# A change to a kernel

A Trainium2 kernel in raw Bass. Each change is traced through the code before it is run; then its result is given, and at the end why.

## The inputs

From the reference program:

~~~python
D_MODEL = 1024
BATCH = 1
SEQ = 512
DEPTH = 1
DEC_BATCH = 8
DEC_SEQ = 4
PAST_LEN = 1024
PAGE_SIZE = 128
NSA_HEADS = 8
NSA_KV = 2
HEAD_DIM = 64
NSA_GROUP = NSA_HEADS // NSA_KV
NSA_W = NSA_HEADS * HEAD_DIM
CMP_STRIDE = 16
CMP_LEN = 2 * CMP_STRIDE
CMP_HID = 128
SEL_BLK = 64
SEL_TOPK = 16
WINDOW = 512
Q_BLOCK = 64
ROPE_THETA = 500000.0
ROPE_DIM = HEAD_DIM // 4
HG_HEADS = 4
HG_DK = 128
HG_DV = 128
HG_W = HG_HEADS * HG_DV
HG_CHUNK = 32
MIX_W = NSA_W + HG_W
MEM_LEN = 256
CA_HEADS = 4
CA_HD = D_MODEL // CA_HEADS
FFN_HID = -(-8 * D_MODEL // (3 * 256)) * 256
IN_SIZES = [NSA_W, 3 * NSA_HEADS] + [NSA_KV * HEAD_DIM] * 6 + [HG_W] * 4
N_IN = sum(IN_SIZES)
EPS = 1e-6
FORCE_SCORE = 1e4
NEG = -1e30
kernel_name = "hymba_nsa_hgrn2_decoder_step"
~~~

## The kernel

This version passes the check below. Parts that the changes do not touch are left out, as marked.

~~~python
from contextlib import ExitStack
import numpy as np
import concourse.bass as bass
from concourse import mybir
F32 = mybir.dt.float32
F32R = mybir.dt.float32r
I32 = mybir.dt.int32
ALU = mybir.AluOpType
ACT = mybir.ActivationFunctionType
AX = mybir.AxisListType.X
P = 128
DM = 1024
KT = DM // P
SEQ = 512
DB, DS = 8, 4
NSMP = DB * DS
TOK = SEQ + NSMP
HALF = TOK // 2
QT = SEQ // P
# ... lines 20 to 22 left out
NH, NG, HD = 8, 2, 64
NR = NH // NG
GW = NG * HD
# ... lines 26 to 28 left out
WIN = 512
CHID = 128
HH, HK = 4, 128
# ... lines 32 to 36 left out
NEG = -1e30
SCALE = HD ** -0.5
CSCALE = CD ** -0.5
CSEG = PAST // STR
NCB = CSEG - 1
PSEG = SEQ // STR
NPB = PSEG - 1
C_Q, C_G, C_CK, C_SK, C_WK, C_HQ, C_HF, C_HI, C_HG = 0, 512, 536, 792, 1048, 1304, 1816, 2328, 2840
# ... lines 45 to 47 left out
RAWS, XKS = 4, 4
ROWV = 88
V_MIX, V_CA, V_MEM, V_FFN, V_FIN, V_NSA, V_HG, V_LB, V_PEK, V_PEV = 0, 8, 16, 24, 32, 40, 44, 48, 56, 72
def constants():
    f = np.float32
    rows = np.arange(P)
# ... lines 54 to 82 left out
    parts["jidx"] = np.tile(np.arange(16), (P, 1))
# ... lines 84 to 90 left out
        n += v.shape[1]
        cols.append(v.astype(f))
# ... lines 93 to 98 stand in the diff
def plan():
    ring, last, chunks = [], {}, []
    splits, free, signalled = [], [], [0]
    def item(*n):
        ring.append(n)
# ... lines 104 to 106 left out
        last[n] = len(ring) - 1
# ... lines 108 to 138 left out
    for kv in range(2):
        chunk("w1", kv)
    def tiles(x):
# ... lines 142 to 156 left out
    heads = [(i, g, r) for i in range(QT) for g in range(NG) for r in range(NR)]
# ... lines 158 to 160 left out
    for n in range(len(heads)):
        if n % 8 == 0:
            item("PTc", n // 8)
# ... lines 164 to 178 stand in the diff
    item("A", 0, 0)
    item("A", 0, 1)
# ... lines 181 to 185 left out
        half(c, 1, key=(c, "s"))
# ... lines 187 to 257 left out
    item("sum", 3)
    for tt in range(QT + 1):
# ... lines 260 to 270 stand in the diff
def bc(ap, axis, n):
    ap = ap.unsqueeze(axis)
    shape = list(ap.shape)
    shape[axis] = n
    return ap.broadcast_to(shape)
def build(nc, a, out, cat):
    ring, hold, chunk_last, chunks, splits, split_free, raws, heads = plan()
    ctx = ExitStack()
    with ctx:
        sems = {}
        def sem(name):
            if name not in sems:
                sems[name] = ctx.enter_context(nc.semaphore(name))
            return sems[name]
        base = {}
        def sb(name, cols):
            base[name] = nc.sbuf_base
            return ctx.enter_context(nc.sbuf_tensor(name, [P, cols], F32))
        RING = [ctx.enter_context(nc.psum_tensor(f"ring{k}", [P, 1024], F32)) for k in range(3)]
        HOLD = ctx.enter_context(nc.psum_tensor("hold", [P, 1024], F32))
        psum_full = sem("psum_full")
        psum_free = [sem(f"psum_free{k}") for k in range(3)]
        hold_full, hold_free = sem("hold_full"), sem("hold_free")
        X = sb("x_res", KT * TOK)[:, :].rearrange("p (k t) -> p k t", k=KT)
# ... lines 295 to 297 left out
        CST = sb("cst", sum(n for _, n in cat.values()))
        GV = sb("vectors", ROWV)
        ones = sb("ones", P)
        small = sb("small", 512)
        PGID = ctx.enter_context(nc.sbuf_tensor("page_of_partition", [P, DB], I32))
        PGROW = ctx.enter_context(nc.sbuf_tensor("page_rows", [P, DB], I32))
        RSTD = sb("rstd", TOK)
        MEAN = sb("mean_square", TOK)
        def cst(name):
            at, n = cat[name]
            return CST[:, at:at + n]
        ident = cst("ident")
# ... lines 310 to 313 left out
        def take(phase, n, first=None):
            at = top.get(phase, 0) if first is None else first
            top[phase] = at + n
            assert top[phase] <= ARENA, (phase, top[phase])
            return A[:, at:at + n]
# ... lines 319 to 323 left out
        qT = take("nsa", NR * TOK).rearrange("p (r t) -> p r t", r=NR)
        qrT = take("nsa", NR * TOK).rearrange("p (r t) -> p r t", r=NR)
        kT = take("nsa", 2 * TOK).rearrange("p (s t) -> p s t", s=2)
        vtok = take("nsa", 5 * 2 * GW).rearrange("p (t s d) -> p t s d", t=5, s=2)
        qbd = take("nsa", 512).rearrange("p (k n) -> p k n", k=2)
        gates = take("nsa", 5 * 24).rearrange("p (t n) -> p t n", t=5)
        gsmp = take("nsa", 6).rearrange("p (r n) -> p r n", r=2)
# ... lines 331 to 339 stand in the diff
        vc = take("nsa", 9 * GW).rearrange("p (b n) -> p b n", b=9)
        w2 = take("nsa", 2 * HD).rearrange("p (k n) -> p k n", k=2)
        T0 = top["nsa"]
# ... lines 343 to 351 left out
        cP = take("nsa", 992)
        PTc = qT.rearrange("p r t -> p (r t)")[:, 0:2 * 1024].rearrange("p (s n) -> p s n", s=2)
# ... lines 354 to 364 stand in the diff
                      for n in (TOK // 2, TOK // 4, SEQ // 8, SEQ // 16, SEQ // 32, SEQ // 64, SEQ // 128)]
# ... lines 366 to 369 left out
        T[0] = hF
        AP_ = take("hg", HH * SEQ).rearrange("p (h t) -> p h t", h=HH)
        AS_ = take("hg", HH * NSMP).rearrange("p (h t) -> p h t", h=HH)
# ... lines 373 to 388 left out
        mkT = take("ca", 2048, lo_at + HH * TOK).rearrange("p (k n) -> p k n", k=KT)
# ... lines 390 to 396 stand in the diff
            return nc.alloc_sbuf_tensor_at(name, [P, n], F32R, offset=at)[:, :]
        HIDH, HIDL = [rounded(n, base["arena"] + 4 * FT * TOK * x, FT * TOK).rearrange("p (k t) -> p k t", k=FT)
# ... lines 399 to 408 left out
        NTS = [None, KX[:, :, 0:TOK]]
# ... lines 410 to 417 stand in the diff
        msc = small[:, 184:186]
# ... lines 419 to 423 left out
        def wsl(name):
# ... lines 425 to 432 stand in the diff
            return XKP if CGROUPS[x][1] == 2 else (XKA, XKB)[CGROUPS[x][1]]
        def cross_in(kind, b):
            x = [load[:2] for load in CLOADS].index((kind, b))
            k = CLOADS[x][2]
            return RC[k], cload[k], 16 * sum(load[2] == k for load in CLOADS[:x + 1])
# ... lines 438 to 459 stand in the diff
        BY_ROWS, KH = ("cmp", "sel", "win", "q0", "q1", "hi0", "hi1", "wk", "wv"), KT // 2
# ... lines 461 to 469 left out
        def half_of(T, x, kk=KT, cols=P):
            return T[:, x % 2, 0:kk * cols].rearrange("p (k n) -> p k n", k=kk)
        def split_slot_free(e, x):
            if x < 2:
                return
            kind, what = split_free[x - 2]
# ... lines 476 to 479 left out
        class SplitsLo:
            def __init__(self, e, ops, first):
                self.e, self.ops, self.x = e, ops, first
            def upto(self, x):
                while self.x <= x:
                    w, kk, cols, _, _ = split_view(list(splits)[self.x])
# ... lines 486 to 492 left out
        def full(e, key):
            e.wait_ge(psum_full, ring[key] + 1)
        def evac(e, key):
            e.wait_ge(psum_free[ring[key] % 3], ring[key] // 3 + 1)
        def slot(key):
            return RING[ring[key] % 3]
        def freed(key):
            return psum_free[ring[key] % 3]
        block = ctx.enter_context(nc.Block())
        @block.tensor
        def _(pe):
            mm, tr = nc.tensor.matmul, nc.tensor.transpose
            def open_item(key):
                i = ring[key]
                if i >= 3:
                    pe.wait_ge(psum_free[i % 3], i // 3)
                return RING[i % 3]
            def open_hold(key):
                if hold[key]:
                    pe.wait_ge(hold_free, hold[key])
                return HOLD
# ... lines 514 to 627 left out
                    last.then_inc(psum_full, 1)
# ... lines 629 to 635 stand in the diff
                    last = tr(ps[:, j * rows:(j + 1) * rows], raw[0:rows, j * GW:(j + 1) * GW],
# ... lines 637 to 730 left out
            def weigh(n):
# ... lines 732 to 741 left out
                for s in range(2):
                    for k in range(i + 1):
                        at = (s * (i + 1) + k) * P
                        last = mm(o[:, 1 + s], PTb[:, n % 2, at:at + P], vtok[:, k, s, g * HD:(g + 1) * HD],
# ... lines 746 to 751 stand in the diff
            for n in range(len(heads)):
# ... lines 753 to 759 left out
                    last.then_inc(psum_full, 1)
# ... lines 761 to 804 stand in the diff
                    last = tr(ps[:, j * P:(j + 1) * P], sS[:, j * P:(j + 1) * P], ident)
                last.then_inc(psum_full, 1)
                ps = open_item(("sPT", rd, 1))
# ... lines 808 to 838 stand in the diff
            SMP_AT = (0, HH * NSMP, HH * NSMP + HH * NSMP // 2)
# ... lines 840 to 991 left out
            def sample_scores(x):
                if x == 0:
                    pe.wait_ge(sem("cross_diag"), 1)
                    open_hold(("cS",))
                for u in range(2):
                    evac(pe, ("cx", x, u))
                for kk in range(2):
                    for q in range(4):
                        at = (2 * (q % 2) + kk) * MEM
                        last = mm(HOLD[32 * q:32 * q + 32, 0:MEM], qbc[:, 2 * (x % 4) + kk, 2 * q + x // 4, :],
                                  KT4[2 * (x % 2) + q // 2][:, at:at + MEM], start=(x == 0 and kk == 0),
                                  stop=(x == 7 and kk == 1))
                last.then_inc(hold_full if x == 7 else sem("cross_keys_used"), 1)
# ... lines 1005 to 1140 left out
        def p4(ps, cols=256):
            return ps[:, 0:4 * cols].rearrange("p (t n) -> p t n", t=4)
        @block.scalar
        def _(act):
            fn = nc.scalar.activation
            step = Steps(act, "act_step")
            COPY, EXP = ACT.Copy, ACT.Exp
# ... lines 1148 to 1150 left out
            def copy_out(key, out_, in_):
                full(act, key)
                fn(out_, in_, COPY).then_inc(freed(key), 1)
# ... lines 1154 to 1259 left out
                key = ("xk", kv, group_tiles(kv, g4)[j])
# ... lines 1261 to 1304 left out
            def exps(n):
                i, g, r = heads[n]
                act.wait_ge(sem("row_max"), n + 1)
                ps, L = slot(("S", n)), (i + 1) * P
                for s in range(2):
                    at = (g * NR + r) * 3 + 1 + s
                    ins = fn(Pb[:, n % 2, s * 512:s * 512 + L], ps[:, s * 512:s * 512 + L], EXP,
                             bias=snm[:, 2 * (n % 2) + s:2 * (n % 2) + s + 1], scale=SCALE,
                             accum_out=DEN[:, i, at:at + 1])
# ... lines 1314 to 1319 left out
            for n in range(len(heads)):
# ... lines 1321 to 1323 left out
                w = 2 * (i + 1) * P
# ... lines 1325 to 1350 stand in the diff
                key = ("hf", h)
                full(act, key)
                fn(two(hK[:, h, :]), halves(slot(key)), EXP, scale=-1.0).then_inc(freed(key), 1)
# ... lines 1354 to 1548 left out
        def _(dve):
# ... lines 1550 to 1661 left out
                dve.sem_inc(sem("q_diag"), 1)
# ... lines 1663 to 1719 left out
            def row_max(n):
                i = heads[n][0]
                key = ("S", n)
                full(dve, key)
                s2 = slot(key)[:, :].rearrange("p (s n) -> p s n", s=2)
                diag = s2[:, :, i * P:(i + 1) * P]
                step(tt_(diag, diag, bc(cst("causal"), 1, 2), ALU.add))
                mx = smx[:, 2 * (n % 2):2 * (n % 2) + 2]
                step(v.tensor_reduce(mx, s2[:, :, 0:(i + 1) * P], AX, ALU.max))
                if n >= 2:
                    evac(dve, ("S", n - 2))
                ts(snm[:, 2 * (n % 2):2 * (n % 2) + 2], mx, -SCALE, None, ALU.mult).then_inc(sem("row_max"), 1)
            def mix_branches(i, g):
                dve.wait_ge(hold_full, hold[("o", i, g)] + 1)
                evac(dve, ("S", i * 8 + g * 4 + 3))
                step(v.reciprocal(rc12, DEN[:, i, g * 12:(g + 1) * 12]))
                step(tt_(rc12, rc12, gates[:, i, g * 12:(g + 1) * 12], ALU.mult))
                tt_(osum.rearrange("p (n d) -> p n d", n=12), HOLD[:, 0:768].rearrange("p (n d) -> p n d", n=12),
                    bc(rc12, 2, HD), ALU.mult).then_inc(hold_free, 1)
# ... lines 1739 to 1766 stand in the diff
                                ALU.add).then_inc(freed(key), 1)
                evac(dve, key)
# ... lines 1769 to 1803 stand in the diff
                step(v.tensor_reduce(o2, acc.rearrange("p b d -> p d b"), AX, ALU.add))
                step(ts(o2[:, 0:HD], o2[:, 0:HD], cst("isg")[:, 0:1], None, ALU.mult))
# ... lines 1806 to 1811 stand in the diff
            for n, tl in ((P, slice(0, QT)), (NSMP, slice(QT, QT + 1))):
# ... lines 1813 to 1838 left out
            def total(L):
                _, _, pairs, _ = spans(L)
# ... lines 1841 to 1858 left out
            def take_scores(L):
# ... lines 1860 to 1862 left out
                acc = past(AP_.rearrange("p h t -> p (h t)"), L).rearrange("p (x k) n -> p x k n", x=HH * QT)
# ... lines 1864 to 2103 left out
            for tt in range(1, QT, 2):
                key = ("y", tt)
                full(dve, key)
                ts(ymid[:, tt, :], slot(key)[:, :], rs5[:, tt:tt + 1], None, ALU.mult).then_inc(freed(key), 1)
        @block.gpsimd
        def _(pool):
            g = nc.gpsimd
            g.memset(ss, 0.0).then_inc(sem("sums_cleared"), 1)
            g.memset(ones[:, :], 1.0).then_inc(sem("ones"), 1)
            gather_list = [k for k in raws if gathered_tile(k)]
# ... lines 2114 to 2128 stand in the diff
            g.memset(qtok[:, QT, :], 0.0).then_inc(sem("cleared"), 1)
            g.memset(ksw[:, QT, :, :].rearrange("p s d -> p (s d)"), 0.0).then_inc(sem("cleared"), 1)
            pool.wait_ge(sem("pages_in"), 16 * NPAGE)
            pool.wait_ge(sem("cst_in"), 16)
            g.tensor_scalar(PGROW[:, :], PGID[:, :], float(PROWS), cst("page_row"), ALU.mult,
                            ALU.add).then_inc(sem("page_rows"), 1)
# ... lines 2135 to 2175 left out
            pool.wait_ge(sem("cmp_rows_out"), 32)
            pool.sem_inc(sem("t_stored"), 1)
            gather(16 - (RAWS - 1))
            pool.wait_ge(hold_full, hold[("h", 1, 0)] + 1)
            g.memset(qr0[HD:P], 0.0).then_inc(sem("q_padded"), 1)
            pool.wait_ge(sem("q0_copied"), 1)
# ... lines 2182 to 2193 stand in the diff
                    pool.wait_ge(hold_full, hold[("dSs", h - 2)] + 1)
                g.tensor_tensor(Vbd[0:NSMP, h % 2, :].rearrange("p (b e) -> p b e", b=DB),
# ... lines 2196 to 2206 left out
            for n in range(2):
                for b in range(DB):
                    rows = (WIN - DS) * GW
                    src = a["cache_win_" + "kv"[n]].rearrange("l b t g d -> (l b) (t g d)")[b, DS * GW:WIN * GW]
# ... lines 2211 to 2252 left out
        def _(sp):
            def cols(name, at, n):
                return a[name][0, :, at:at + n].rearrange("(k p) n -> p k n", p=P)
            src = {("cmp",): cols("w_in", C_CK, 256), ("sel",): cols("w_in", C_SK, 256),
# ... lines 2257 to 2274 left out
            def weights(name):
                n = chunks[name]
                if n >= WRING:
                    before_ = order[n - WRING]
                    if before_ in chunk_last:
                        sp.wait_ge(psum_full, chunk_last[before_] + 1)
                    else:
                        sp.wait_ge(sem("weights_lo"), max(x for name_, x in splits.items() if name_[:-1] == before_) + 1)
                s = src[name]
# ... lines 2284 to 2303 stand in the diff
                    sp.dma_start(XST[0:NSMP, QT, :], a["x_sample"].rearrange("b t n -> (b t) n")).then_inc(
                        sem(f"x_in{QT}"), 16)
                    sp.dma_start(CST[:, 0:P], a["tables"][:, 0:P]).then_inc(sem("ident_in"), 16)
            for name, at, rows in (("norm_mix", V_MIX, 8), ("norm_ca", V_CA, 8), ("norm_mem", V_MEM, 8),
                                   ("norm_ffn", V_FFN, 8), ("nsa_out_norm", V_NSA, 4), ("hg_out_norm", V_HG, 4)):
                sp.dma_start(VECS[at:at + rows, :], a[name][0].rearrange("(k p) -> k p", p=P)).then_inc(sem("vec_in"), 16)
            sp.dma_start(VECS[V_FIN:V_FIN + 8, :], a["final_norm"].rearrange("(k p) -> k p", p=P)).then_inc(sem("vec_in"), 16)
            sp.dma_start(VECS[V_LB:V_LB + 8, :], a["hg_lb_logits"].rearrange("l (k p) -> (l k) p", p=P)).then_inc(
                sem("vec_in"), 16)
            for n in range(2):
                sp.dma_start(VECS[V_PEK + 16 * n:V_PEK + 16 * n + 16, :], a["cmp_pe_" + "kv"[n]][0].rearrange(
                    "(k t) d -> k (t d)", t=2)).then_inc(sem("vec_in"), 16)
                sp.dma_start(w2[:, n, :], a["cmp_w2_" + "kv"[n]][0]).then_inc(sem("w2_in"), 16)
            weights(order[0])
            sp.dma_start(CST[:, P:], a["tables"][:, P:]).then_inc(sem("cst_in"), 16)
            weights(order[1])
            for n in range(NPAGE):
                sp.dma_start(PGID[n * PROWS:(n + 1) * PROWS, :],
                             bc(a["page_table"][:, n], 0, PROWS),
# ... lines 2323 to 2336 stand in the diff
            sp.wait_ge(sem("smp_o"), 2)
# ... lines 2338 to 2340 left out
            sp.wait_ge(sem("smp_o_out0"), 16 * 4)
            sp.wait_ge(sem("smp_o_out1"), 16 * 4)
            sp.dma_start(otok[0:NSMP, QT, :], scr_o).then_inc(sem("smp_o_in"), 16)
# ... lines 2344 to 2405 left out
~~~

## The check

Each version is built for the chip and then run in the instruction-level simulator with its race detector on. The run must end, and the outputs must be finite and agree with the reference within bounds. A version can fail by a data race, a semaphore race, a deadlock, NaN or inf, wrong values, a read of memory that it has not written, or a refusal by the build. The simulator fills memory that was never written with NaN and refuses most reads of bytes that still belong to an earlier tile. The race detector takes semaphore waits and drains, with what follows from them, as order. Queue order serves between TensorE's matmuls and transposes, except in the row-tile case below; on another engine it does not order a compute instruction's write after an earlier compute instruction's read, whatever the distance. It also counts as data races, when nothing orders them, two engines on one PSUM bank and 32-partition quadrant, reads included; two matmuls from different row tiles of one tiling mode into one bank and quadrant; and two Pool instructions in which different Q7 cores both read or both write the same 16 partitions, the cores being counted from each operand's start partition. A wait on an engine's compute instruction covers its earlier compute instructions. Most reads of SBUF or PSUM bytes last written under another tensor's name are refused, padding included.

## Change 1, to the kernel above

~~~diff
--- before.py
+++ after.py
@@ -93,6 +93,7 @@
     return at, np.ascontiguousarray(np.concatenate(cols, 1), dtype=f)
 CLOADS = [("k", 0, 0), ("k", 2, 1), ("k", 4, 2), ("k", 6, 3), ("k", 1, 4), ("k", 3, 5), ("k", 5, 0), ("k", 7, 1),
           ("v", 0, 2), ("v", 2, 3), ("v", 4, 4), ("v", 6, 5), ("v", 1, 0), ("v", 3, 1), ("v", 5, 2), ("v", 7, 3)]
+SMS_AT, IMP_AT = 22, 27
 CGROUPS = [(0, 2), (0, 0), (0, 1), (1, 2), (1, 0), (1, 1)]
 def group_tiles(kv, g4):
     return [8] if g4 == 2 else [4 * g4 + j for j in range(4)]
@@ -164,15 +165,21 @@
         item("PT", n)
         if n + 2 < len(heads):
             item("S", n + 2)
-    for rd in range(2):
-        item("sms", rd)
-        item("imp", rd)
-        for b in range(4):
-            item("skT", rd, b)
-        for b in range(4):
-            item("wkT", rd, b)
+        for rd in range(2):
+            if n in (SMS_AT, IMP_AT):
+                item("sms" if n == SMS_AT else "imp", rd)
+    def sample_keys(rd):
+        item("wkT", rd, 0)
+        item("wkT", rd, 1)
+        item("Sw", rd)
         item("sPT", rd, 0)
         item("sPT", rd, 1)
+    for b in range(4):
+        item("skT", 0, b)
+    sample_keys(0)
+    for b in range(4):
+        item("skT", 1, b)
+    sample_keys(1)
     for c in ("hf", "hq"):
         for n in range(2):
             by_feature(c, n)
@@ -260,11 +267,10 @@
         item("y", tt)
     hold = [("h",) + x for x in CGROUPS] + [("o", i, g) for i in range(QT) for g in range(NG)]
     for rd in range(2):
-        hold += [("Ss", rd), ("Sw", rd), ("PV", rd)]
+        hold += [("Ss", rd), ("PV", rd)]
     hold += [("As",)] + [("dSs", h) for h in range(HH)] + [("cS",), ("cO",)]
     raws = [("c", kv, n) for kv, g4 in CGROUPS for n in group_tiles(kv, g4)]
-    for rd in range(2):
-        raws += [(k, rd, b) for k in ("sk", "wk", "sv", "wv") for b in range(4)]
+    raws += [(k, rd, b) for rd in range(2) for k in ("sk", "sv") for b in range(4)]
     return ({n: i for i, n in enumerate(ring)}, {n: i for i, n in enumerate(hold)}, last,
             {n: i for i, n in enumerate(chunks)}, {n: i for i, n in enumerate(splits)}, free,
             {n: i for i, n in enumerate(raws)}, heads)
@@ -331,9 +337,8 @@
         DEN = take("nsa", 4 * 24).rearrange("p (i n) -> p i n", i=4)
         RAW = take("nsa", RAWS * 1024).rearrange("p (s n) -> p s n", s=RAWS)
         XKA = take("nsa", XKS * 1024)
-        XK = XKA.rearrange("p (s n) -> p s n", s=XKS)
-        HX = take("nsa", 2 * 504).rearrange("p (s n) -> p s n", s=2)
-        HT = take("nsa", 504)
+        HXA = take("nsa", 3 * 504)
+        HX, HT = HXA[:, 0:1008].rearrange("p (s n) -> p s n", s=2), HXA[:, 1008:1512]
         qr0 = XKA[:, 0:NR * SEQ].rearrange("p (r t) -> p r t", r=NR)
         gateT = XKA[:, 0:TOK]
         kcT = take("nsa", 9 * NCB).rearrange("p (b n) -> p b n", b=9)
@@ -354,11 +359,15 @@
         osum = take("nsa", 768)
         sS = take("nsa", 1056, T0)
         wS = take("nsa", 544)
-        cS = take("nsa", 64)
-        cPn = take("nsa", 64)
         sPT = take("nsa", 1024)
         mPT = take("nsa", 896)
         oacc = take("nsa", 384 + 128 + 64)
+        XK = [XKA[:, 0:1024], XKA[:, 1024:2048]] + [take("nsa", 1024, T0 + 4096 + x * 1024) for x in range(2)]
+        cS, cPn = [[take("nsa", 64) for _ in range(2)] for _ in range(2)]
+        norm_rows = nc.alloc_sbuf_tensor_at("norm_rows", [P, 1024], F32, offset=base["rstd"])[:, :]
+        KV = [RAW[:, x, :] for x in range(RAWS)] + [XKA[:, 2048:3072], XKA[:, 3072:4096],
+                                                    HXA[:, 0:1024], norm_rows]
+        WKV = [x.rearrange("p r t -> p (r t)")[:, 512 * b:512 * (b + 1)] for x in (qT, qrT) for b in range(4)]
         kltok = A[:, 0:HH * 640].rearrange("p (h c n) -> p h c n", h=HH, c=5)
         hi = take("hg", 5 * 512).rearrange("p (t n) -> p t n", t=5)
         T = [None] + [take("hg", HH * n).rearrange("p (h n) -> p h n", h=HH)
@@ -390,7 +399,6 @@
         mv = take("ca", 2048).rearrange("p (m n) -> p m n", m=2)
         qbc = take("ca", 2048).rearrange("p (k b n) -> p k b n", k=KT, b=DB)
         KX = take("ca", 2048).rearrange("p (s n) -> p s n", s=2)
-        norm_rows = nc.alloc_sbuf_tensor_at("norm_rows", [P, 1024], F32, offset=base["rstd"])[:, :]
         KT4 = [KX[:, 0, :], KX[:, 1, :], mst_all[:, 768:1792], norm_rows]
         crow = QC.rearrange("p k t -> p (k t)")[:, 0:DM]
         def rounded(name, at, n):
@@ -410,8 +418,11 @@
         cb, smx, snm = small[:, 0:2], small[:, 2:6], small[:, 6:10]
         pmx = small[:, 16:48]
         rc12 = small[:, 48:60]
-        smx1, snm1, sden, coef = small[:, 60:64], small[:, 64:68], small[:, 68:72], small[:, 72:76]
-        imp, drop, eqj, mn = small[:, 80:96], small[:, 96:112], small[:, 112:128], small[:, 128:130]
+        smx1, snm1, sden, coef = [[small[:, 384 + 16 * rd + x:388 + 16 * rd + x] for rd in range(2)]
+                                  for x in (0, 4, 8, 12)]
+        imp, eqj, mn = small[:, 80:96], small[:, 112:128], small[:, 128:130]
+        drop = [small[:, 416 + 16 * rd:432 + 16 * rd] for rd in range(2)]
+        fresh = [small[:, 256 + 64 * rd:320 + 64 * rd] for rd in range(2)]
         ss, rs5, sm5, t5 = small[:, 130:135], small[:, 136:141], small[:, 192:197], small[:, 198:203]
         lb, lbn, lb1 = small[:, 144:148], small[:, 148:152], small[:, 152:156]
         xmx, xnm, xden = small[:, 160:168], small[:, 168:176], small[:, 176:184]
@@ -425,8 +436,9 @@
             n = chunks[name]
             return W[:, n % WRING, :], wload[n % WRING], 16 * (n // WRING + 1)
         wload = [sem(f"weights_in{k}") for k in range(WRING)]
-        rgather = [sem(f"raw_gathered{k}") for k in range(RAWS)]
+        rgather = [sem(f"raw_gathered{k}") for k in range(2 * RAWS)]
         rload = [sem(f"raw_in{k}") for k in range(RAWS)]
+        wkv_in = [sem(f"window_in{k}") for k in range(2 * RAWS)]
         cload = [sem(f"cross_in{k}") for k in range(6)]
         sload = [sem(f"state_in{k}") for k in range(HH)]
         def block_rows(x):
@@ -438,22 +450,24 @@
         def group_bank(x):
             return HOLD[:, x % 2 * 512:x % 2 * 512 + 512]
         def gathered_tile(name):
-            return (name[0] == "c" and name[2] < 8) or name[0] in ("sk", "sv")
+            return name[0] != "c" or name[2] < 8
+        def raw_slot(name):
+            return raws[name] % RAWS if name[0] == "c" else name[2] + (RAWS if name[0] == "sv" else 0)
         def raw_count(name):
-            n = raws[name]
-            lst = list(raws)
-            c = sum(gathered_tile(lst[m]) == gathered_tile(name) for m in range(n % RAWS, n + 1, RAWS))
-            return (rgather if gathered_tile(name) else rload)[n % RAWS], 16 * c
-        def raw_free(e, n):
-            if n < RAWS:
-                return
-            k = list(raws)[n - RAWS]
-            if k[0] == "c":
-                full(e, ("xk", k[1], k[2]))
-            elif k[0] in ("sk", "wk"):
-                full(e, (k[0] + "T", k[1], k[2]))
+            same = [x for x in raws if raw_slot(x) == raw_slot(name) and gathered_tile(x) == gathered_tile(name)]
+            return (rgather if gathered_tile(name) else rload)[raw_slot(name)], 16 * (same.index(name) + 1)
+        def raw_free(e, name):
+            kind, rd, b = name
+            if kind == "c" or (kind, rd) == ("sk", 0):
+                earlier = [x for x in list(raws)[:raws[name]] if raw_slot(x) == raw_slot(name)]
+                if earlier:
+                    full(e, ("xk",) + earlier[-1][1:])
+            elif kind == "sk":
+                full(e, ("skT", 0, b))
+            elif rd == 0:
+                full(e, ("kvc", 1, 1))
             else:
-                e.wait_ge(sem("values_used"), 8 * k[1] + (4 if k[0] == "wv" else 0) + k[2] + 1)
+                e.wait_ge(sem("values_used"), 1)
         def past(ap, L):
             w = 2 * LEVELS[L]
             return ap.rearrange("p (k w) -> p k w", w=w)[:, :, w // 2:w] if L else ap
@@ -629,7 +643,7 @@
             def cmp_transpose(kv, n):
                 s, c = raw_count(("c", kv, n))
                 pe.wait_ge(s, c)
-                raw = RAW[:, raws[("c", kv, n)] % RAWS, :]
+                raw = RAW[:, raw_slot(("c", kv, n)), :]
                 rows = P if n < 8 else SEQ // 8
                 ps = open_item(("xk", kv, n))
                 for j in range(8):
@@ -746,6 +760,23 @@
                                   start=(k == 0), stop=(k == i))
                 if r == NR - 1:
                     last.then_inc(hold_full, 1)
+            def sample_compressed(rd):
+                if rd == 0:
+                    pe.wait_ge(sem("q_diag"), 2)
+                    evac(pe, ("kvc", 0, 0))
+                    evac(pe, ("kvc", 0, 1))
+                qd = [qbd[:, k, rd * P:(rd + 1) * P] for k in range(2)]
+                ps = open_item(("sms", rd))
+                for b in range(4):
+                    mm(ps[32 * b:32 * b + 32, 0:NCB], qd[0][:, 32 * b:32 * b + 32], kcT[:, 4 * rd + b, :],
+                       start=True, stop=True)
+                for s in range(2):
+                    last = mm(ps[:, 64 + 32 * s:96 + 32 * s], qd[1], kT[:, s, SEQ:TOK], start=True, stop=True)
+                last.then_inc(psum_full, 1)
+            def sample_importance(rd):
+                ps = open_item(("imp", rd))
+                pe.wait_ge(sem("smp_cmp"), rd + 1)
+                mm(ps[:, 0:64], cst("gsum"), cPn[rd], start=True, stop=True).then_inc(psum_full, 1)
             score(0)
             cmp_out(1, 1)
             score(1)
@@ -761,44 +792,46 @@
                 probs_t(n)
                 if n + 2 < len(heads):
                     score(n + 2)
+                if n in (SMS_AT, IMP_AT):
+                    for rd in range(2):
+                        sample_compressed(rd) if n == SMS_AT else sample_importance(rd)
                 if n:
                     weigh(n - 1)
             weigh(len(heads) - 1)
-            def raw_keys_t(kind, rd, b, tiles):
-                s, c = raw_count((kind, rd, b))
+            def selected_keys_t(rd, b):
+                s, c = raw_count(("sk", rd, b))
                 pe.wait_ge(s, c)
-                ps = open_item((kind + "T", rd, b))
-                for j in range(tiles):
-                    last = tr(ps[:, j * P:(j + 1) * P], RAW[:, raws[(kind, rd, b)] % RAWS, j * P:(j + 1) * P], ident)
+                ps = open_item(("skT", rd, b))
+                for j in range(8):
+                    last = tr(ps[:, j * P:(j + 1) * P], KV[b][:, j * P:(j + 1) * P], ident)
                 last.then_inc(psum_full, 1)
-            pe.wait_ge(sem("q_diag"), 2)
-            evac(pe, ("kvc", 0, 0))
-            evac(pe, ("kvc", 0, 1))
-            for rd in range(2):
-                qd = [qbd[:, k, rd * P:(rd + 1) * P] for k in range(2)]
-                ps = open_item(("sms", rd))
+            def window_keys_t(rd, p):
+                ps = open_item(("wkT", rd, p))
+                for x in range(2):
+                    b = 2 * p + x
+                    pe.wait_ge(wkv_in[b], 16 * (rd + 1))
+                    for j in range(4):
+                        last = tr(ps[:, (4 * x + j) * P:(4 * x + j + 1) * P], WKV[b][:, j * P:(j + 1) * P], ident)
+                last.then_inc(psum_full, 1)
+            def selected_scores(rd):
+                open_hold(("Ss", rd))
                 for b in range(4):
-                    mm(ps[32 * b:32 * b + 32, 0:NCB], qd[0][:, 32 * b:32 * b + 32], kcT[:, 4 * rd + b, :],
-                       start=True, stop=True)
-                for s in range(2):
-                    last = mm(ps[:, 64 + 32 * s:96 + 32 * s], qd[1], kT[:, s, SEQ:TOK], start=True, stop=True)
+                    evac(pe, ("skT", rd, b))
+                for c in range(2):
+                    for b in range(4):
+                        rows = slice(32 * b, 32 * b + 32)
+                        last = mm(HOLD[rows, c * 512:(c + 1) * 512], qbd[:, 1, rd * P + 32 * b:rd * P + 32 * b + 32],
+                                  XK[b][:, c * 512:(c + 1) * 512], start=True, stop=True)
+                last.then_inc(hold_full, 1)
+            def window_scores(rd):
+                ps = open_item(("Sw", rd))
+                for p in range(2):
+                    evac(pe, ("wkT", rd, p))
+                for b in range(4):
+                    last = mm(ps[32 * b:32 * b + 32, 0:512], qbd[:, 1, rd * P + 32 * b:rd * P + 32 * b + 32],
+                              XK[b // 2][:, b % 2 * 512:b % 2 * 512 + 512], start=True, stop=True)
                 last.then_inc(psum_full, 1)
-                ps = open_item(("imp", rd))
-                pe.wait_ge(sem("smp_cmp"), rd + 1)
-                mm(ps[:, 0:64], cst("gsum"), cPn, start=True, stop=True).then_inc(psum_full, 1)
-                for kind, tiles, hk in (("sk", 8, "Ss"), ("wk", 4, "Sw")):
-                    for b in range(5):
-                        if b < 4:
-                            raw_keys_t(kind, rd, b, tiles)
-                        if b == 1:
-                            open_hold((hk, rd))
-                        if b:
-                            evac(pe, (kind + "T", rd, b - 1))
-                            for c in range(tiles // 4):
-                                last = mm(HOLD[32 * (b - 1):32 * b, c * 512:(c + 1) * 512],
-                                          qd[1][:, 32 * (b - 1):32 * b], XK[:, (b - 1) % XKS, c * 512:(c + 1) * 512],
-                                          start=True, stop=True)
-                    last.then_inc(hold_full, 1)
+            def sample_probs_t(rd):
                 ps = open_item(("sPT", rd, 0))
                 pe.wait_ge(sem("smp_sel"), rd + 1)
                 for j in range(8):
@@ -808,31 +841,61 @@
                 pe.wait_ge(sem("smp_win"), rd + 1)
                 tr(ps[0:32, 0:P], sS[:, 1024:1056], ident)
                 tr(ps[0:32, P:2 * P], wS[:, 512:544], ident)
-                tr(ps[0:NCB, 2 * P:3 * P], cPn[:, 0:NCB], ident)
+                tr(ps[0:NCB, 2 * P:3 * P], cPn[rd][:, 0:NCB], ident)
                 for j in range(4):
                     last = tr(ps[:, (3 + j) * P:(4 + j) * P], wS[:, j * P:(j + 1) * P], ident)
                 last.then_inc(psum_full, 1)
+            def sample_out(b, br):
+                return HOLD[32 * b:32 * b + 32, br * P:(br + 1) * P]
+            def fresh_values(br):
+                for b in range(4):
+                    mm(sample_out(b, br), mPT[0:32, (br - 1) * P + 32 * b:(br - 1) * P + 32 * b + 32],
+                       vtok[0:32, QT, br - 1, :], start=True, stop=False)
+            def selected_values(rd):
                 evac(pe, ("sPT", rd, 0))
                 evac(pe, ("sPT", rd, 1))
                 open_hold(("PV", rd))
-                for br, kind, tiles in ((1, "sv", 8), (2, "wv", 4)):
+                fresh_values(1)
+                for b in range(4):
+                    s, c = raw_count(("sv", rd, b))
+                    pe.wait_ge(s, c)
+                for j in range(8):
                     for b in range(4):
-                        s, c = raw_count((kind, rd, b))
-                        pe.wait_ge(s, c)
-                        o = HOLD[32 * b:32 * b + 32, br * P:(br + 1) * P]
-                        rows = slice(32 * b, 32 * b + 32)
-                        pt = sPT if br == 1 else mPT[:, 384:896]
-                        mm(o, mPT[0:32, (br - 1) * P + 32 * b:(br - 1) * P + 32 * b + 32], vtok[0:32, QT, br - 1, :],
-                           start=True, stop=False)
-                        for j in range(tiles):
-                            last = mm(o, pt[:, j * P + 32 * b:j * P + 32 * b + 32],
-                                      RAW[:, raws[(kind, rd, b)] % RAWS, j * P:(j + 1) * P],
-                                      start=False, stop=(j == tiles - 1))
-                        last.then_inc(sem("values_used"), 1)
+                        last = mm(sample_out(b, 1), sPT[:, j * P + 32 * b:j * P + 32 * b + 32],
+                                  KV[RAWS + b][:, j * P:(j + 1) * P], start=False, stop=(j == 7))
+                last.then_inc(sem("values_used"), 1)
+            def window_values(rd):
                 for b in range(4):
-                    last = mm(HOLD[32 * b:32 * b + 32, 0:P], mPT[0:NCB, 2 * P + 32 * b:2 * P + 32 * b + 32],
-                              vc[0:NCB, 4 * rd + b, :], start=True, stop=True)
+                    mm(sample_out(b, 0), mPT[0:NCB, 2 * P + 32 * b:2 * P + 32 * b + 32], vc[0:NCB, 4 * rd + b, :],
+                       start=True, stop=True)
+                fresh_values(2)
+                for b in range(4):
+                    pe.wait_ge(wkv_in[RAWS + b], 16 * (rd + 1))
+                for j in range(4):
+                    for b in range(4):
+                        last = mm(sample_out(b, 2), mPT[:, 384 + j * P + 32 * b:384 + j * P + 32 * b + 32],
+                                  WKV[RAWS + b][:, j * P:(j + 1) * P], start=False, stop=(j == 3))
                 last.then_inc(hold_full, 1)
+            for b in range(4):
+                selected_keys_t(0, b)
+            window_keys_t(0, 0)
+            selected_scores(0)
+            window_keys_t(0, 1)
+            window_scores(0)
+            sample_probs_t(0)
+            selected_keys_t(1, 0)
+            selected_values(0)
+            selected_keys_t(1, 1)
+            window_values(0)
+            selected_keys_t(1, 2)
+            selected_keys_t(1, 3)
+            window_keys_t(1, 0)
+            selected_scores(1)
+            window_keys_t(1, 1)
+            window_scores(1)
+            sample_probs_t(1)
+            selected_values(1)
+            window_values(1)
             for c in ("hf", "hq"):
                 for n in range(2):
                     feature_major(c, n)
@@ -1325,26 +1388,41 @@
                 copy_out(("PT", n), PTb[:, n % 2, 0:w], slot(("PT", n))[:, 0:w])
                 if n + 2 < len(heads):
                     exps(n + 2)
-            for rd in range(2):
-                act.wait_ge(sem("smp_cmp_in"), rd + 1)
-                fn(cPn[:, 0:NCB], cS[:, 0:NCB], EXP, bias=snm1[:, 0:1], scale=SCALE,
-                   accum_out=sden[:, 0:1]).then_inc(sem("smp_cmp_exp"), 1)
-                for kind, w in (("sk", 1024), ("wk", 512)):
-                    for b in range(4):
-                        key = (kind + "T", rd, b)
-                        copy_out(key, XK[:, b % XKS, 0:w], slot(key)[:, 0:w])
+                if n == SMS_AT:
+                    for rd in range(2):
+                        act.wait_ge(sem("smp_cmp_in"), rd + 1)
+                        fn(cPn[rd][:, 0:NCB], cS[rd][:, 0:NCB], EXP, bias=snm1[rd][:, 0:1], scale=SCALE,
+                           accum_out=sden[rd][:, 0:1]).then_inc(sem("smp_cmp_exp"), 1)
+            def sample_exps(rd):
                 act.wait_ge(sem("smp_sel_in"), rd + 1)
-                fn(sS, sS, EXP, bias=snm1[:, 1:2], scale=SCALE,
-                   accum_out=sden[:, 1:2]).then_inc(sem("smp_sel"), 1)
+                fn(sS, sS, EXP, bias=snm1[rd][:, 1:2], scale=SCALE,
+                   accum_out=sden[rd][:, 1:2]).then_inc(sem("smp_sel"), 1)
                 act.wait_ge(sem("smp_win_in"), rd + 1)
-                fn(wS, wS, EXP, bias=snm1[:, 2:3], scale=SCALE,
-                   accum_out=sden[:, 2:3]).then_inc(sem("smp_win"), 1)
+                fn(wS, wS, EXP, bias=snm1[rd][:, 2:3], scale=SCALE,
+                   accum_out=sden[rd][:, 2:3]).then_inc(sem("smp_win"), 1)
+            def sample_probs(rd):
                 copy_out(("sPT", rd, 0), sPT, slot(("sPT", rd, 0))[:, :])
                 key = ("sPT", rd, 1)
                 full(act, key)
                 step(fn(mPT[0:32, 0:2 * P], slot(key)[0:32, 0:2 * P], COPY))
                 step(fn(mPT[0:NCB, 2 * P:3 * P], slot(key)[0:NCB, 2 * P:3 * P], COPY))
                 fn(mPT[:, 384:896], slot(key)[:, 384:896], COPY).then_inc(freed(key), 1)
+            def keys_in(kind, rd, x):
+                if kind == "skT" and rd:
+                    act.wait_ge(psum_full, ring[("Sw", 0)] + 1)
+                elif kind == "wkT":
+                    act.wait_ge(hold_full, hold[("Ss", rd)] + 1)
+                copy_out((kind, rd, x), XK[x], slot((kind, rd, x))[:, :])
+            keys_in("skT", 0, 0)
+            keys_in("skT", 0, 1)
+            keys_in("wkT", 0, 0)
+            sample_exps(0)
+            sample_probs(0)
+            keys_in("skT", 1, 0)
+            keys_in("skT", 1, 1)
+            keys_in("wkT", 1, 0)
+            sample_exps(1)
+            sample_probs(1)
             split_to(splits[("hf", 1, 0)])
             act.wait_ge(sem("smp_o"), 2)
             def forget(h):
@@ -1739,28 +1817,22 @@
                 dve.wait_ge(hold_free, hold[("o", i, g)] + 1)
                 step(v.tensor_reduce(otok[:, i, g * 256:(g + 1) * 256].rearrange("p (r d) -> p r d", r=NR),
                                      osum.rearrange("p (r b d) -> p r d b", r=NR, b=3), AX, ALU.add))
-            row_max(0)
-            row_max(1)
-            for n in range(len(heads)):
-                if n + 2 < len(heads):
-                    row_max(n + 2)
-                if n and n % 4 == 0:
-                    mix_branches((n - 1) // 8, (n - 1) // 4 % 2)
-            mix_branches(QT - 1, 1)
-            for rd in range(2):
+            def sample_max(rd):
                 key = ("sms", rd)
                 full(dve, key)
                 ps = slot(key)
-                step(cp(cS[:, 0:NCB], ps[:, 0:NCB]))
-                if rd == 0:
-                    step(v.memset(cPn, 0.0))
-                step(tt_(sS[:, 1024:1056], ps[:, 64:96], cst(f"snew{rd}"), ALU.add))
-                tt_(wS[:, 512:544], ps[:, 96:128], cst(f"snew{rd}"), ALU.add).then_inc(freed(key), 1)
-                step(v.tensor_reduce(smx1[:, 0:1], cS[:, 0:NCB], AX, ALU.max))
-                ts(snm1[:, 0:1], smx1[:, 0:1], -SCALE, None, ALU.mult).then_inc(sem("smp_cmp_in"), 1)
+                step(cp(cS[rd][:, 0:NCB], ps[:, 0:NCB]))
+                step(v.memset(cPn[rd], 0.0))
+                tt_(fresh[rd].rearrange("p (s n) -> p s n", s=2), ps[:, 64:128].rearrange("p (s n) -> p s n", s=2),
+                    bc(cst(f"snew{rd}"), 1, 2), ALU.add).then_inc(freed(key), 1)
+                evac(dve, key)
+                step(v.tensor_reduce(smx1[rd][:, 0:1], cS[rd][:, 0:NCB], AX, ALU.max))
+                ts(snm1[rd][:, 0:1], smx1[rd][:, 0:1], -SCALE, None, ALU.mult).then_inc(sem("smp_cmp_in"), 1)
+            def sample_scaled(rd):
                 dve.wait_ge(sem("smp_cmp_exp"), rd + 1)
-                step(v.reciprocal(coef[:, 0:1], sden[:, 0:1]))
-                ts(cPn, cPn, coef[:, 0:1], None, ALU.mult).then_inc(sem("smp_cmp"), 1)
+                step(v.reciprocal(coef[rd][:, 0:1], sden[rd][:, 0:1]))
+                ts(cPn[rd], cPn[rd], coef[rd][:, 0:1], None, ALU.mult).then_inc(sem("smp_cmp"), 1)
+            def sample_dropped(rd):
                 key = ("imp", rd)
                 full(dve, key)
                 v.tensor_reduce(imp, slot(key)[:, 0:64].rearrange("p (j c) -> p j c", c=4), AX,
@@ -1769,35 +1841,65 @@
                 step(v.tensor_reduce(mn[:, 0:1], imp[:, 1:15], AX, ALU.min))
                 step(stt(eqj[:, 0:14], imp[:, 1:15], mn[:, 0:1], cst("jidx")[:, 1:15], ALU.is_le, ALU.mult))
                 step(v.tensor_reduce(mn[:, 1:2], eqj[:, 0:14], AX, ALU.max))
-                step(ts(drop, cst("jidx"), mn[:, 1:2], NEG, ALU.is_equal, ALU.mult))
+                step(ts(drop[rd], cst("jidx"), mn[:, 1:2], NEG, ALU.is_equal, ALU.mult))
+            row_max(0)
+            row_max(1)
+            for n in range(len(heads)):
+                if n + 2 < len(heads):
+                    row_max(n + 2)
+                if n and n % 4 == 0:
+                    mix_branches((n - 1) // 8, (n - 1) // 4 % 2)
+                for rd in range(2):
+                    if n == SMS_AT:
+                        sample_max(rd)
+                    elif n == SMS_AT + 2:
+                        sample_scaled(rd)
+                    elif n == IMP_AT + 1:
+                        sample_dropped(rd)
+            mix_branches(QT - 1, 1)
+            def keys_in(kind, rd, x):
+                key = (kind, rd, x)
+                full(dve, key)
+                if kind == "skT" and rd:
+                    dve.wait_ge(psum_full, ring[("Sw", 0)] + 1)
+                elif kind == "wkT":
+                    dve.wait_ge(hold_full, hold[("Ss", rd)] + 1)
+                cp(XK[x], slot(key)[:, :]).then_inc(freed(key), 1)
+            def sample_scores(rd):
+                step(cp(sS[:, 1024:1056], fresh[rd][:, 0:32]))
+                step(cp(wS[:, 512:544], fresh[rd][:, 32:64]))
                 dve.wait_ge(hold_full, hold[("Ss", rd)] + 1)
                 for q in range(2):
                     ins = tt_(sS[:, q * 512:(q + 1) * 512].rearrange("p (j k e) -> p j k e", j=4, k=16),
                               HOLD[:, q * 512:(q + 1) * 512].rearrange("p (j k e) -> p j k e", j=4, k=16),
-                              bc(drop, 2, 8).unsqueeze(1).broadcast_to([P, 4, 16, 8]), ALU.add)
+                              bc(drop[rd], 2, 8).unsqueeze(1).broadcast_to([P, 4, 16, 8]), ALU.add)
                     if q:
                         ins.then_inc(hold_free, 1)
                         dve.wait_ge(hold_free, hold[("Ss", rd)] + 1)
                     else:
                         step(ins)
-                step(v.tensor_reduce(smx1[:, 1:2], sS, AX, ALU.max))
-                ts(snm1[:, 1:2], smx1[:, 1:2], -SCALE, None, ALU.mult).then_inc(sem("smp_sel_in"), 1)
-                dve.wait_ge(hold_full, hold[("Sw", rd)] + 1)
-                cp(wS[:, 0:512], HOLD[:, 0:512]).then_inc(hold_free, 1)
-                dve.wait_ge(hold_free, hold[("Sw", rd)] + 1)
+                step(v.tensor_reduce(smx1[rd][:, 1:2], sS, AX, ALU.max))
+                ts(snm1[rd][:, 1:2], smx1[rd][:, 1:2], -SCALE, None, ALU.mult).then_inc(sem("smp_sel_in"), 1)
+                keys_in("wkT", rd, 1)
+                key = ("Sw", rd)
+                full(dve, key)
+                cp(wS[:, 0:512], slot(key)[:, 0:512]).then_inc(freed(key), 1)
+                evac(dve, key)
                 w0 = wS[:, 0:512].rearrange("p (j n) -> p j n", j=4)[:, :, 0]
                 step(tt_(w0, w0, cst("swin"), ALU.add))
-                step(v.tensor_reduce(smx1[:, 2:3], wS, AX, ALU.max))
-                ts(snm1[:, 2:3], smx1[:, 2:3], -SCALE, None, ALU.mult).then_inc(sem("smp_win_in"), 1)
+                step(v.tensor_reduce(smx1[rd][:, 2:3], wS, AX, ALU.max))
+                ts(snm1[rd][:, 2:3], smx1[rd][:, 2:3], -SCALE, None, ALU.mult).then_inc(sem("smp_win_in"), 1)
+            def sample_mixed(rd):
+                c = coef[rd]
                 dve.wait_ge(sem("smp_sel"), rd + 1)
                 dve.wait_ge(sem("smp_win"), rd + 1)
                 dve.wait_ge(sem("gsmp_in"), 16 * 8)
-                step(v.reciprocal(coef[:, 1:3], sden[:, 1:3]))
-                step(tt_(coef[:, 1:3], coef[:, 1:3], gsmp[:, rd, 1:3], ALU.mult))
-                step(cp(coef[:, 0:1], gsmp[:, rd, 0:1]))
+                step(v.reciprocal(c[:, 1:3], sden[rd][:, 1:3]))
+                step(tt_(c[:, 1:3], c[:, 1:3], gsmp[:, rd, 1:3], ALU.mult))
+                step(cp(c[:, 0:1], gsmp[:, rd, 0:1]))
                 dve.wait_ge(hold_full, hold[("PV", rd)] + 1)
                 acc = oacc[:, 0:384].rearrange("p (b d) -> p b d", b=3)
-                tt_(acc, HOLD[:, 0:384].rearrange("p (b d) -> p b d", b=3), bc(coef[:, 0:3], 2, P),
+                tt_(acc, HOLD[:, 0:384].rearrange("p (b d) -> p b d", b=3), bc(c[:, 0:3], 2, P),
                     ALU.mult).then_inc(hold_free, 1)
                 dve.wait_ge(hold_free, hold[("PV", rd)] + 1)
                 o2, o3 = oacc[:, 384:512], oacc[:, 512:576]
@@ -1806,6 +1908,14 @@
                 if rd:
                     dve.wait_ge(sem("smp_o_out0"), 16 * 4)
                 stt(o3, o2[:, HD:P], cst("isg")[:, 1:2], o2[:, 0:HD], ALU.mult, ALU.add).then_inc(sem("smp_o"), 1)
+            keys_in("skT", 0, 2)
+            keys_in("skT", 0, 3)
+            sample_scores(0)
+            sample_mixed(0)
+            keys_in("skT", 1, 2)
+            keys_in("skT", 1, 3)
+            sample_scores(1)
+            sample_mixed(1)
             dve.wait_ge(sem("smp_o_in"), 16)
             dve.sem_inc(sem("otok_done"), 1)
             dve.wait_ge(sem("nsa_squares"), 1)
@@ -2114,15 +2224,14 @@
             gathered = [0]
             def gather(count):
                 for name in gather_list[gathered[0]:gathered[0] + count]:
-                    n = raws[name]
-                    raw_free(pool, n)
+                    raw_free(pool, name)
                     if name[0] == "c":
                         src, b = a["cache_cmp_" + "kv"[name[1]]], name[2]
                     else:
                         src, b = a["cache_sel_" + name[0][1]], 4 * name[1] + name[2]
-                    g.indirect_dma_start(RAW[:, n % RAWS, :], None, src.rearrange(
+                    g.indirect_dma_start(KV[raw_slot(name)], None, src.rearrange(
                         "l n (r t) g d -> (l n r) (t g d)", r=PROWS), bass.IndirectOffsetOnAxis(
-                            PGROW[:, b:b + 1], axis=0)).then_inc(rgather[n % RAWS], 16)
+                            PGROW[:, b:b + 1], axis=0)).then_inc(raw_count(name)[0], 16)
                 gathered[0] += count
             full(pool, ("xn", KT - 1))
             g.memset(qbd.rearrange("p k n -> p (k n)"), 0.0).then_inc(sem("cleared"), 1)
@@ -2182,12 +2291,11 @@
             g.memset(qrT[0:HD, :, 0:SEQ], 0.0).then_inc(sem("q_padded"), 1)
             lo = SplitsLo(pool, g, DVE_SPLITS + 1)
             lo.upto(splits[("hf", 0, 1)])
-            gather(12)
+            gather(16)
             pool.wait_ge(sem("smp_o"), 1)
             for b in range(4):
                 g.dma_start(scr_o[DS * b:DS * b + DS, :].rearrange("t (h d) -> h t d", h=NH),
                             oacc[32 * b:32 * b + 32, 512:576]).then_inc(sem("smp_o_out0"), 16)
-            gather(4)
             lo.upto(splits[("hg", 0, 0)])
             def values_diag(h):
                 if h >= 2:
@@ -2284,20 +2392,15 @@
                 kk, w = s.shape[1], s.shape[2]
                 dst, loaded, _ = wsl(name)
                 sp.dma_start(dst[:, 0:kk * w].rearrange("p (k n) -> p k n", k=kk), s).then_inc(loaded, 16)
-            def raw_tile(name):
-                n = raws[name]
-                slot_, s = RAW[:, n % RAWS, :], rload[n % RAWS]
-                kind = name[0]
-                if kind == "c" and name[2] == 8:
-                    raw_free(sp, n)
-                    sp.wait_ge(sem("cmp_rows_out"), 32)
-                    sp.dma_start(slot_[0:SEQ // 8, :], out["p_cmp_" + "kv"[name[1]]].rearrange(
-                        "l b (p t) g d -> (l b p) (t g d)", t=8)).then_inc(s, 16)
-                elif kind in ("wk", "wv"):
-                    raw_free(sp, n)
-                    b = 4 * name[1] + name[2]
-                    sp.dma_start(slot_[:, 0:512], a["cache_win_" + kind[1]][0, b].rearrange(
-                        "(p t) g d -> p (t g d)", t=4)).then_inc(s, 16)
+            def prompt_rows(kv):
+                name = ("c", kv, 8)
+                raw_free(sp, name)
+                sp.wait_ge(sem("cmp_rows_out"), 32)
+                sp.dma_start(RAW[0:SEQ // 8, raw_slot(name), :], out["p_cmp_" + "kv"[kv]].rearrange(
+                    "l b (p t) g d -> (l b p) (t g d)", t=8)).then_inc(raw_count(name)[0], 16)
+            def window_rows(kv, rd, b):
+                sp.dma_start(WKV[RAWS * kv + b], a["cache_win_" + "kv"[kv]][0, 4 * rd + b].rearrange(
+                    "(p t) g d -> p (t g d)", t=4)).then_inc(wkv_in[RAWS * kv + b], 16)
             for tt in range(QT):
                 sp.dma_start(XST[:, tt, :], a["x_prompt"][0, tt * P:(tt + 1) * P, :]).then_inc(sem(f"x_in{tt}"), 16)
                 if tt == 0:
@@ -2323,14 +2426,21 @@
                              allow_slow_non_contiguous=True).then_inc(sem("pages_in"), 16)
             for c in order[2:8]:
                 weights(c)
-            raw_tile(("c", 0, 8))
-            raw_tile(("c", 1, 8))
+            prompt_rows(0)
+            prompt_rows(1)
             weights(("hf", 0))
             weights(("hf", 1))
             weights(("hq", 0))
-            for name in raws:
-                if name[0] != "c":
-                    raw_tile(name)
+            sp.wait_ge(hold_full, hold[("o", QT - 1, 1)] + 1)
+            for kv in range(2):
+                for b in range(4):
+                    window_rows(kv, 0, b)
+            for b in range(4):
+                full(sp, ("wkT", 0, b // 2))
+                window_rows(0, 1, b)
+            sp.wait_ge(hold_full, hold[("PV", 0)] + 1)
+            for b in range(4):
+                window_rows(1, 1, b)
             def state(h):
                 sp.dma_start(S0[:, h, :].rearrange("p (b e) -> p b e", b=DB),
                              a["state_hgrn"][0, :, h].rearrange("b d e -> d b e")).then_inc(sload[h], 16)
~~~

### Trace

1. Hunks in order.
 - Constants: `SMS_AT, IMP_AT = 22, 27`.
 - `plan`: the `sms` and `imp` items move into the heads loop. `wkT` becomes two items per round, `Sw` moves from hold to ring, and the `wk`/`wv` raws go.
 - Buffers: `HXA`, four `XK` tiles, per-round `cS`/`cPn`, `norm_rows` allocated earlier, `KV` (8 tiles), `WKV` over `qT`/`qrT`.
 - `small`: per-round `smx1`, `snm1`, `sden`, `coef`, `drop`, and a new `fresh`.
 - Semaphores: `rgather` x8, new `wkv_in` x8, new `raw_slot`/`raw_count`/`raw_free`.
 - PE: `sample_compressed` and `sample_importance` called at n=22 and n=27, then the sample sequence in a new order.
 - ACT: compressed exps at n=22, `keys_in`, `sample_exps`, `sample_probs`.
 - DVE: `sample_max` at n=22, `sample_scaled` at 24, `sample_dropped` at 28, then `keys_in`/`sample_scores`/`sample_mixed`.
 - Pool: `gather(16)` into `KV`. SP: `prompt_rows`, `window_rows`.

2. Arena placement. From `T0`: 1056+544+1024+896+576 = 4096, so `XK[2]` begins exactly where `oacc` ends, at `T0 + 4096`. The two tiles end at T0+6144, and the four 64-column tiles `cS`/`cPn` end at T0+6400. `cS` and `cPn` are now live during the heads loop; the head temporaries in lines 343 to 351 are left out, so whether they reach T0+6144 cannot be settled here. The limit ARENA is left out too.

3. `small`: `fresh` is 256:384, the statistics 384:416, `drop` 416:448. Inside 512 and disjoint from each other and from the printed names.

4. Does `WKV` overwrite live queries? `qT` and `qrT` hold 4*544 = 2176 columns each, and 4*512 = 2048 are used. SP first does `sp.wait_ge(hold_full, hold[("o", QT - 1, 1)] + 1)`, which the last `weigh` raises; that wait covers every earlier TensorE read of `qT`, `qrT` and `PTc`. The second key round waits for `full(sp, ("wkT", 0, b // 2))`, the reader of those bytes. This closes on those two waits.

5. Values slots: `KV[4..7]` for round 0 wait on `full(e, ("kvc", 1, 1))`, the last compressed output, so `XKA` and `HX` have been consumed by the PE. `qr0` covers only `XKA[:, 0:2048]`, while `KV[4]` starts at 2048. Round 1 waits on `values_used` >= 1, raised on the last selected-value matmul of round 0. `norm_rows` is written and read under its own name. RSTD's later users are partly left out.

6. The `sms` placement against the 3-slot ring. Let PT22 have index a. The order is PT22 a, S24 a+1, sms0 a+2, sms1 a+3, PT23 a+4, S25 a+5. `open_item` waits for the release of item i-3. sms0 needs S23 (ACT `exps(23)` at its n=21), sms1 needs PT22 (ACT copy), PT23 needs S24 (ACT `exps(24)`), and S25 needs sms0. DVE at n=22 does `row_max(24)`, then `sample_max(0)`, whose `.then_inc(freed(key), 1)` releases sms0, and only at n=23 `row_max(25)`. ACT's wait on `smp_cmp_in` at n=22 comes after `exps(24)`. No cycle here.

7. At n=24, DVE does `row_max(26)`, `mix_branches(2, 1)`, then `sample_scaled`, waiting on `smp_cmp_exp`, which ACT raised at n=22. PE reaches `weigh(23)` at n=24 with no need of `smp_cmp`. Satisfied.

8. The `imp` placement, with the same table. At n=27 the plan emits PT27 b, S29 b+1, then `item("sms" if n == SMS_AT else "imp", rd)` gives imp0 b+2, imp1 b+3. At n=28, 28 % 8 = 4, so there is no PTc; PT28 is b+4 and S30 is b+5 (30 < 32 heads). Slots: S30 has the slot of b+2, which is imp0.

9. Who releases imp0? Only the reduction in `sample_dropped`: `v.tensor_reduce(imp, slot(key)[:, 0:64]...` ending `ALU.add).then_inc(freed(key), 1)`. It is called under `elif n == IMP_AT + 1`, that is at DVE trip n=28. What precedes it in that trip? `if n + 2 < len(heads): row_max(n + 2)`, that is `row_max(30)`, which begins with `full(dve, key)` for ("S", 30): `psum_full >= ring[S30] + 1`.

10. The PE side at n=28: `probs_t(28)`, then `score(n + 2)` = `score(30)`. Opening S30 runs `pe.wait_ge(psum_free[i % 3], i // 3)` with i = b+5. Each ring item raises its slot's counter once, so that count requires the release of b+2, imp0. Thus PE stands at S30 waiting for DVE to release imp0, while DVE stands at `row_max(30)` waiting for S30 to be produced. `psum_full` cannot reach S30's count another way: it counts PE completions in ring order, and PE is in order here.

11. Could a hidden item shift the count? The printed plan lines from `for n in range(len(heads))` through the `imp` loop adjoin by their line numbers, and PTc is the only other item. Even with one more, imp0 and imp1 would hold two of the three slots until after `row_max(30)`; PT28 and S30 then could not both pass. Could ACT help? ACT's `exps(30)` waits for `row_max` 31, after the block, and it never touches `imp`. The `sms` case in step 6 differs because its release is in the same DVE trip, n=22, rather than one trip later.

12. The rest, briefly. In round 0, XK[0] and XK[1] are reused for `wkT` after `hold_full` of `Ss`, and for round 1's `skT` after `Sw`; those waits match the PE readers. The DVE order `keys_in("wkT", rd, 1)` inside `sample_scores` follows `Ss`, as PE does. These come after the heads loop and are not reached.

13. Weighing: step 2's overlap depends on unseen sizes. The cycle in steps 8 to 10 is certain on every schedule: DVE at `row_max(30)` needs S30, S30 needs imp0's slot, and imp0's slot needs DVE's later call of `sample_dropped`. The forecast is a deadlock at head 28 of the loop, before any output can be compared.

Verdict before the run: it deadlocks (chance of passing: 4 in 100).

### Result

The version deadlocked.

~~~text
DeadlockException: Deadlock detected!
simulate(): machine quiescent with 54 timeline(s) still parked — deadlock:
  core 0 I-11024: parked on SemWait { wait: SyncWait { sync_type: semaphore, id: 100, ant_name: Some("psum_full"), wait_mode: sem_ge_imm, wait_value: Some(132), wait_reg: None }, receive_overhead_ns: 7 }
  core 0 I-12446: parked on SemWait { wait: SyncWait { sync_type: semaphore, id: 100, ant_name: Some("psum_full"), wait_mode: sem_ge_imm, wait_value: Some(137), wait_reg: None }, receive_overhead_ns: 8 }
  core 0 I-12811: parked on SemWait { wait: SyncWait { sync_type: semaphore, id: 104, ant_name: Some("hold_full"), wait_mode: sem_ge_imm, wait_value: Some(14), wait_reg: None }, receive_overhead_ns: 0 }
  core 0 I-1821: parked on SemWait { wait: SyncWait { sync_type: semaphore, id: 103, ant_name: Some("psum_free2"), wait_mode: sem_ge_imm, wait_value: Some(43), wait_reg: None }, receive_overhead_ns: 29 }
[cut]
~~~

## Trying a fix

Steps 8 to 10 found it: `psum_full` 132 is `row_max(30)` awaiting ring item 131, S30; `psum_free2` 43 is PE opening 131, awaiting imp0, item 128. `elif n == IMP_AT + 1` puts the release too late; it belongs to trip 27.

~~~diff
--- before.py
+++ after.py
@@ -1855,5 +1855,5 @@
                     elif n == SMS_AT + 2:
                         sample_scaled(rd)
-                    elif n == IMP_AT + 1:
+                    elif n == IMP_AT:
                         sample_dropped(rd)
             mix_branches(QT - 1, 1)
~~~

At trip 27 the Vector engine runs `row_max(29)`, then releases imp0 and imp1, items 128 and 129, so S30 and PT29 get their slots. Their matmuls need only S28, PT27 and `smp_cmp`, all supplied without a later Vector call. No count or space changes. The risk is what the deadlock hid: the new sample sequence, `norm_rows` over RSTD, and the overlap with the head temporaries in left-out lines. The printed waits of that sequence close, so a pass is likelier. Chance of passing: 77 in 100.

The patched version passed the check.

The pass confirms that releasing imp0 and imp1 in trip 27 ends the deadlock, and that the sequence behind it, with `norm_rows` and the overlap that the forecast left open over left-out lines, holds under the check; the patched version was not run on a chip. The patch cures the order without adding a wait. It gives up only the one-trip delay of `sample_dropped`. No other printed place needed mending to pass the check.

## Why change 1 failed

The deciding rule comes from the code: `open_item` reopens a slot only after item i - 3 is freed, so that release may not stand behind the consumer's own wait for item i. Before the change the `imp` items followed the heads loop, and DVE freed each in ring order.

A chip would hang too (not run): the Trainium skill's overview says engines synchronise only through semaphores, and its hang page lists unsatisfiable waits as a cause.

The trace in hindsight. The forecast was right; steps 8 to 10 decided it and hold.

Step 2 rested on left-out lines: the head temporaries and ARENA. The patched version keeps that layout, so its pass settles the doubt for the simulator only. Steps 4 and 12, and the second round of step 5, on buffer reuse, were not reached in full in the failing run; the patched version leaves those lines unchanged and passes.

To carry over. When extra items enter a ring shared with a software-pipelined loop, count which later item reuses each slot, and check that the consumer frees it before any wait of its own that depends on that later item, directly or through another engine.
